# A change to a kernel

A Trainium2 kernel in Tile for eight cores. Each change is traced through the code before it is run; then its result is given, and at the end why.

## The inputs

From the reference program:

~~~python
D_MODEL = 2048
BATCH = 1
SEQ = 512
DEPTH = 1
GRID_W = 64
MIX_WIDTH = D_MODEL
CONV_WIDTH = MIX_WIDTH // 2
NA_HEADS = 16
NA_HEAD_DIM = (MIX_WIDTH - CONV_WIDTH) // NA_HEADS
NA_WIDTH = NA_HEADS * NA_HEAD_DIM
CONV_KERNEL = 31
WIN_ROWS_MAX = 8
WIN_COLS = 16
D_FF = 4 * D_MODEL
IN_COLS = 2 * CONV_WIDTH + 3 * NA_WIDTH
RMS_EPS = 1e-6
LN_EPS = 1e-5
NEG_INF = -1e30
kernel_name = "hybrid_conv_natten_encoder"
_drawn_inputs = setup_float32
def setup_float32(seed: int = 0) -> dict:
    key = jax.random.key(0)
    ks = jax.random.split(key, 16)
    f32 = jnp.float32
    x = jax.random.normal(ks[0], (BATCH, SEQ, D_MODEL), f32)
    w_in = jax.random.normal(ks[1], (DEPTH, D_MODEL, IN_COLS), f32) * D_MODEL ** -0.5
    w_dw = jax.random.normal(ks[2], (DEPTH, CONV_KERNEL, CONV_WIDTH), f32) * CONV_KERNEL ** -0.5
    b_dw = jax.random.normal(ks[3], (DEPTH, CONV_WIDTH), f32) * 0.01
    conv_ln_g = 1.0 + 0.05 * jax.random.normal(ks[4], (DEPTH, CONV_WIDTH), f32)
    conv_ln_b = 0.01 * jax.random.normal(ks[5], (DEPTH, CONV_WIDTH), f32)
    rpb = 0.02 * jax.random.normal(ks[6], (DEPTH, NA_HEADS, 2 * WIN_ROWS_MAX - 1, 2 * WIN_COLS - 1), f32)
    w_out = jax.random.normal(ks[7], (DEPTH, MIX_WIDTH, D_MODEL), f32) * MIX_WIDTH ** -0.5
    w_up = jax.random.normal(ks[8], (DEPTH, D_MODEL, D_FF), f32) * D_MODEL ** -0.5
    w_down = jax.random.normal(ks[9], (DEPTH, D_FF, D_MODEL), f32) * D_FF ** -0.5
    pre_mix_g = 1.0 + 0.05 * jax.random.normal(ks[10], (DEPTH, D_MODEL), f32)
    post_mix_g = 1.0 + 0.05 * jax.random.normal(ks[11], (DEPTH, D_MODEL), f32)
    pre_mlp_g = 1.0 + 0.05 * jax.random.normal(ks[12], (DEPTH, D_MODEL), f32)
    post_mlp_g = 1.0 + 0.05 * jax.random.normal(ks[13], (DEPTH, D_MODEL), f32)
    return {"x": x, "w_in": w_in, "w_dw": w_dw, "b_dw": b_dw, "conv_ln_g": conv_ln_g,
            "conv_ln_b": conv_ln_b, "rpb": rpb, "w_out": w_out, "w_up": w_up, "w_down": w_down,
            "pre_mix_g": pre_mix_g, "post_mix_g": post_mix_g, "pre_mlp_g": pre_mlp_g,
            "post_mlp_g": post_mlp_g}
def setup_float32(seed=0):
    import zlib
    import numpy as np
    out = dict(_drawn_inputs(seed))
    spreads = {}
    factors = {'b_dw': 4.321, 'conv_ln_b': 7.182, 'rpb': 8.0}
    for name, (base, spread) in spreads.items():
        noise = np.random.default_rng([zlib.crc32(name.encode()), seed]).standard_normal(out[name].shape)
        drawn = base * np.exp(spread * noise) if base else spread * noise
        out[name] = __import__('jax').numpy.asarray(drawn.astype(out[name].dtype))
    for name, factor in factors.items():
        out[name] = (out[name] * factor).astype(out[name].dtype)
    return out
def setup_inputs():
    return {k: jnp.asarray(v).astype(jnp.bfloat16) for k, v in setup_float32(0).items()}
~~~

## The kernel

This version passes the check below.

~~~python
from contextlib import ExitStack
from concourse import mybir
import concourse.bass as bass
from concourse.masks import make_identity
AX = ("core_a", "core_b", "hbm")
BF = mybir.dt.bfloat16
F32 = mybir.dt.float32
ALU = mybir.AluOpType
ACTF = mybir.ActivationFunctionType
AXX = mybir.AxisListType.X
GROUPS = [list(range(8))]
NEG = -1.0e30
def input_shard_spec():
    return {
        "x": (None, AX, None),
        "w_up": (None, None, AX),
        "w_down": (None, AX, None),
        "w_dw": (None, None, AX),
        "b_dw": (None, AX),
        "rpb": (None, AX, None, None),
    }
def kernel(tc, ins, outs):
    nc = tc.nc
    ins = {k: v[:] for k, v in ins.items()}
    out = outs[0]
    x, w_in, w_out = ins["x"][0], ins["w_in"][0], ins["w_out"][0]
    w_up, w_down = ins["w_up"][0], ins["w_down"][0]
    SYNC = mybir.DependencyInfo(mybir.DependencyClass.Sync, mybir.DependencyReason.DATA)
    ET = mybir.EngineType
    with (
        tc.tile_pool(name="sb", bufs=1) as sb,
        tc.tile_pool(name="wk", bufs=2) as wk,
        tc.tile_pool(name="ps", bufs=1, space=bass.MemoryType.PSUM) as ps,
        tc.tile_pool(name="dr", bufs=1, space=bass.MemoryType.DRAM) as dr,
        ExitStack() as stack,
    ):
        stack.enter_context(tc.manual_schedule(engines={ET.PE, ET.DVE, ET.Activation, ET.Pool, ET.SP}))
        hist = []
        def after(inst, *deps):
            for d in deps:
                tc.add_manual_dep(inst.ins, d.ins.name, SYNC, reason="order")
            return inst
        def load(dst, src, depth=4, dep=None):
            d = nc.sync.dma_start(dst, src)
            if len(hist) >= depth:
                after(d, hist[-depth])
            if dep is not None:
                after(d, dep)
            hist.append(d)
            return d
        def bank(i, shape, dt, name):
            return ps.tile(shape, dt, tag=f"b{i}", name=name)
        def bc(ap, shape, axis):
            return ap.unsqueeze(axis).broadcast_to(shape)
        def opened(stream, outs_, n):
            return tc.collective(replica_groups=GROUPS, shared_outs=outs_, sems=n, stream=stream)
        def send(cc, i, dst, src, **kw):
            inc = cc.remote_dma_broadcast_einops(dst, src, remote_sem=cc.sems[i], **kw)
            cc.wait_inc(cc.sems[i], inc, acquire=[dst])
        def gather(dst, src, stream, repeat="R p f -> S p R f", **kw):
            with tc.collective(replica_groups=GROUPS, shared_outs=[dst], sems=1, stream=stream) as cc:
                inc = cc.remote_dma_broadcast_einops(dst, src, remote_sem=cc.sems[0], **(({"repeat": repeat} if repeat else {}) | kw))
                cc.wait_inc(cc.sems[0], inc, acquire=[dst])
        xo = sb.tile([64, 2048], BF, name="xo")
        nc.sync.dma_start(xo[:, 0:1024], x[:, 0:1024])
        pva = sb.tile([16, 128], BF, name="pva")
        nc.scalar.dma_start(xo[:, 1024:2048], x[:, 1024:2048])
        nc.sync.dma_start(pva[:], ins["pre_mix_g"].rearrange("o (k p) -> (o k) p", p=128))
        woA = sb.tile([128, 4, 2048], BF, name="woA", tag="A")
        wot = [woA[:, 0:2], woA[:, 2:4]] + [sb.tile([128, 2, 2048], BF, name=f"wo{i}", tag=f"w{i}")[:] for i in range(6)]
        wo_v = w_out.rearrange("(k p) c -> p k c", p=128)
        def load_wo(k, hf):
            load(wot[k // 2][:, k % 2, 1024 * hf : 1024 * hf + 1024], wo_v[:, k, 1024 * hf : 1024 * hf + 1024])
        for hf in range(2):
            load_wo(8, hf)
        pid = nc.sync.partition_id()
        win = sb.tile([128, 16, 5, 128], BF, name="win", tag="B")
        win_v = w_in.rearrange("(k p) (s c) -> p k s c", p=128, s=5)
        def load_win(k0, k1, s, **kw):
            return load(win[:, k0:k1, s, :], win_v[:, k0:k1, s, bass.ds(pid * 128, 128)], **kw)
        wl = [[load_win(4 * p, 4 * p + 4, s, depth=5) for s in (2, 3, 4)] for p in range(4)]
        for s in (1, 0):
            for q in range(4):
                load_win(4 * q, 4 * q + 4, s)
        zpad = sb.tile([1, 16], BF, name="zpad")
        nc.vector.memset(zpad[:], 0.0)
        junk = sb.tile([128, 512], BF, name="junk")
        nc.vector.memset(junk[:], 0.0)
        ident = sb.tile([128, 128], BF, name="ident")
        make_identity(nc, ident[:])
        rpbd = dr.tile([946], BF, name="rpbd")
        nc.scalar.dma_start(rpbd[0:8].unsqueeze(0), zpad[:, 0:8])
        nc.scalar.dma_start(rpbd[938:946].unsqueeze(0), zpad[:, 8:16])
        nc.scalar.dma_start(rpbd[8:938], ins["rpb"].flatten())
        pv = sb.tile([80, 128], BF, name="pv")
        nc.scalar.dma_start(pv[48:79, :], ins["w_dw"][0])
        nc.scalar.dma_start(pv[79:80, :], ins["b_dw"])
        nc.scalar.dma_start(pv[0:16, :], ins["pre_mlp_g"].rearrange("o (k p) -> (o k) p", p=128))
        nc.scalar.dma_start(pv[16:32, :], ins["post_mix_g"].rearrange("o (k p) -> (o k) p", p=128))
        nc.scalar.dma_start(pv[32:40, :], ins["conv_ln_g"].rearrange("o (k p) -> (o k) p", p=128))
        nc.scalar.dma_start(pv[40:48, :], ins["conv_ln_b"].rearrange("o (k p) -> (o k) p", p=128))
        ones_f = sb.tile([128, 128], F32, name="ones_f")
        nc.vector.memset(ones_f[:], 1.0)
        eps6 = sb.tile([128, 1], F32, name="eps6")
        nc.vector.memset(eps6[:], 1e-6)
        onesm = sb.tile([128, 128], BF, name="onesm")
        nc.vector.memset(onesm[:], 1.0 / 1024)
        onesd = sb.tile([128, 128], BF, name="onesd")
        nc.vector.memset(onesd[:], 1.0 / 2048)
        nc.scalar.preload_act_table_set("natural_log_exp_and_others")
        warm = bank(6, [128, 512], F32, "warm")
        def warmup(n):
            for _ in range(n):
                nc.tensor.matmul(warm[:], junk[:, 0:128], junk[:], start=True, stop=True)
        warmup(5)
        gpp = bank(2, [128, 16], BF, "gpp")
        nc.tensor.transpose(gpp[:], pva[:], ident[0:16, 0:16])
        g_pre = sb.tile([128, 16], F32, name="g_pre")
        nc.vector.tensor_copy(g_pre[:], gpp[:])
        xop = [bank(b, [128, 4, 64], BF, f"xop{p}") for p, b in enumerate((5, 0, 1, 7))]
        xgo = sb.tile([128, 16, 64], BF, name="xgo")
        xg = [sb.tile([128, 8, 4, 64], BF, name=f"xg{p}", tag=f"C{p}") for p in range(4)]
        rb = sb.tile([128, 512], F32, name="rb", tag="rb")
        rbr = rb[:].rearrange("p (r n) -> p r n", r=8)
        xblk = ExitStack()
        xcc = xblk.enter_context(opened("x", [t_[:] for t_ in xg] + [rbr], 5))
        def send_x(p, *deps):
            sl = slice(4 * p, 4 * p + 4)
            ev = nc.vector.tensor_tensor(out=xgo[:, sl, :], in0=xop[p][:],
                                         in1=bc(g_pre[:, sl], [128, 4, 64], 2), op=ALU.mult)
            after(ev, *deps)
            send(xcc, p, xg[p][:].rearrange("p r k n -> p r (k n)"), xgo[:, sl, :].rearrange("p k n -> p (k n)"),
                 repeat="R p f -> S p R f")
        for p in range(4):
            for m in range(4 * p, 4 * p + 4):
                nc.tensor.transpose(xop[p][:, m % 4, :], xo[:, 128 * m : 128 * m + 128], ident[0:64, 0:64])
            if p < 2:
                send_x(p)
        warmup(7)
        Lr = sb.tile([128, 2, 249], BF, name="Lr")
        base = rpbd[:]
        flip = sb.tile([128, 128], BF, name="flip")
        nc.gpsimd.memset(flip[:], 0.0)
        nc.gpsimd.affine_select(out=flip[:], in_=flip[:], compare_op=ALU.not_equal, fill=1.0,
                                base=-127, pattern=[[1, 128]], channel_multiplier=1)
        msk = sb.tile([128, 3, 32], F32, name="msk")
        nc.gpsimd.memset(msk[:], 0.0)
        def keep(ap, n, step, base_, mult):
            nc.gpsimd.affine_select(out=ap, in_=ap, compare_op=ALU.is_ge, fill=NEG, base=base_,
                                    pattern=[[step, n]], channel_multiplier=mult)
        keep(msk[:, 0, :], 32, 8, 71, -1)
        keep(msk[:, 0, 16:32], 16, -8, 8 * (7 - 16), 1)
        keep(msk[:, 1, :], 32, 8, 7, -1)
        keep(msk[:, 1, :], 32, -8, 8 * 15, 1)
        keep(msk[:, 2, 0:16], 16, 8, 8 * (-16) + 71, -1)
        keep(msk[:, 2, 16:32], 16, -8, 8 * 7, 1)
        for h in range(2):
            nc.gpsimd.dma_start(
                Lr[:, h, :],
                bass.AP(base.tensor, base.offset + h * 465, [[1, 16], [31, 8], [1, 249]]),
            )
        send_x(2, wl[1][1])
        send_x(3)
        acc = {s: bank(b, [128, 512], F32, f"acc{s}") for s, b in ((2, 2), (3, 3), (4, 4))}
        def proj(s, ks):
            for k in ks:
                nc.tensor.matmul(acc[s][:].rearrange("p (r n) -> p r n", r=8), win[:, k, s, :],
                                 xg[k // 4][:, :, k % 4, :], start=k == 0, stop=k == 15)
        for s in (2, 3, 4):
            proj(s, range(0, 4))
        for s in (2, 3, 4):
            proj(s, range(4, 8))
        ss = sb.tile([64, 4], F32, name="ss")
        sqj = sb.tile([64, 1024], BF, name="sqj", tag="bm0")
        nc.scalar.activation(sqj[:], xo[:, 0:1024], ACTF.Square, accum_out=ss[:, 0:1])
        nc.scalar.activation(sqj[:], xo[:, 1024:2048], ACTF.Square, accum_out=ss[:, 1:2])
        nc.vector.tensor_tensor(out=ss[:, 2:3], in0=ss[:, 0:1], in1=ss[:, 1:2], op=ALU.add)
        rdg = sb.tile([64, 64], F32, name="rdg")
        nc.vector.tensor_scalar(out=rdg[:], in0=ident[0:64, 0:64], scalar1=ss[:, 2:3], scalar2=None, op0=ALU.mult)
        rbp = bank(6, [128, 64], F32, "rbp")
        nc.tensor.matmul(rbp[:], ones_f[0:64, :], rdg[:], start=True, stop=True)
        rbo = sb.tile([128, 64], F32, name="rbo")
        nc.scalar.activation(rbo[:], rbp[:], ACTF.Ln, scale=1.0 / 2048, bias=eps6[:])
        nc.scalar.activation(rbo[:], rbo[:], ACTF.Exp, scale=-0.5)
        nc.scalar.preload_act_table_set("exp_and_others")
        send(xcc, 4, rbr, rbo[:], repeat="R p f -> S p R f")
        xblk.close()
        xT = sb.tile([128, 16, 64], BF, name="xT")
        for p in range(4):
            nc.scalar.copy(xT[:, 4 * p : 4 * p + 4, :], xop[p][:])
        pvp = bank(7, [128, 80], BF, "pvp")
        nc.tensor.transpose(pvp[:, 0:80], pv[:], ident[0:80, 0:80])
        pvt = sb.tile([128, 80], F32, name="pvt")
        nc.vector.tensor_copy(pvt[:], pvp[:, 0:80])
        g_mlp, g_post = pvt[:, 0:16], pvt[:, 16:32]
        ln_g, ln_b, wdw_t, bdw_t = pvt[:, 32:40], pvt[:, 40:48], pvt[:, 48:79], pvt[:, 79:80]
        Lps = bank(1, [128, 2, 249], F32, "Lps")
        nc.tensor.matmul(Lps[:].rearrange("p a b -> p (a b)"), flip[:], Lr[:].rearrange("p a b -> p (a b)"),
                         start=True, stop=True)
        Lf = sb.tile([128, 2, 264], F32, name="Lf", tag="Lf")
        nc.gpsimd.memset(Lf[:], 0.0)
        nc.vector.tensor_copy(Lf[:, :, 0:249], Lps[:])
        bm = [sb.tile([128, 3, 256], F32, name=f"bm{h}", tag=f"bm{h}") for h in range(2)]
        for h in range(2):
            for kind, shift in ((0, 8), (1, 0), (2, -8)):
                lo = max(0, -shift)
                hi = min(32, 32 - shift)
                dst = bm[h][:, kind, :].rearrange("p (c r) -> p c r", r=8)
                lf = Lf[:, h, 0:248].rearrange("p (r c) -> p c r", c=31)
                n_main = min(hi, 31 - shift)
                nc.gpsimd.tensor_tensor(
                    out=dst[:, lo:n_main, :],
                    in0=lf[:, lo + shift : n_main + shift, :],
                    in1=msk[:, kind, lo:n_main].unsqueeze(2).broadcast_to([128, n_main - lo, 8]),
                    op=ALU.add,
                )
                if n_main < hi:
                    lf1 = Lf[:, h, 1:249].rearrange("p (r c) -> p c r", c=31)
                    nc.gpsimd.tensor_tensor(
                        out=dst[:, n_main:hi, :],
                        in0=lf1[:, n_main + shift - 1 : hi + shift - 1, :],
                        in1=msk[:, kind, n_main:hi].unsqueeze(2).broadcast_to([128, hi - n_main, 8]),
                        op=ALU.add,
                    )
                if lo > 0:
                    nc.gpsimd.memset(dst[:, 0:lo, :], NEG)
                if hi < 32:
                    nc.gpsimd.memset(dst[:, hi:32, :], NEG)
        i32 = sb.tile([128, 32], BF, name="i32")
        nc.vector.tensor_copy(i32[:], ident[:, 0:32])
        for b in range(1, 4):
            nc.vector.tensor_tensor(out=i32[:], in0=i32[:], in1=ident[:, 32 * b : 32 * b + 32], op=ALU.add)
        dg = sb.tile([128, 31, 32], BF, name="dg")
        wdh = sb.tile([128, 31], F32, name="wdh")
        nc.vector.tensor_scalar(out=wdh[:], in0=wdw_t, scalar1=0.5, scalar2=None, op0=ALU.mult)
        nc.gpsimd.tensor_tensor(
            out=dg[:], in0=i32[:].unsqueeze(1).broadcast_to([128, 31, 32]),
            in1=wdh[:].unsqueeze(2).broadcast_to([128, 31, 32]), op=ALU.mult)
        up = sb.tile([128, 544], BF, name="up")
        nc.gpsimd.memset(up[:], 0.0)
        for s in (2, 3, 4):
            proj(s, range(8, 12))
        for s in (2, 3, 4):
            proj(s, range(12, 16))
        qkv = {}
        for s in (2, 3, 4):
            qkv[s] = sb.tile([128, 512], BF, name=f"qkv{s}")
            cr = lambda a: a.rearrange("p (r c) -> p r c", r=8)
            nc.vector.tensor_tensor(out=qkv[s][:].rearrange("p (c r) -> p r c", r=8), in0=cr(acc[s][:]), in1=cr(rb[:]),
                                    op=ALU.mult)
        qT, kT, vT = qkv[2], qkv[3], qkv[4]
        acc[1] = bank(5, [128, 512], F32, "acc1")
        acc[0] = bank(6, [128, 512], F32, "acc0")
        wins = (0, 64, 192, 256)
        kinds = (0, 1, 1, 2)
        vblk = ((0, 1), (4, 5), (5, 6), (2, 3))
        yatt = sb.tile([128, 8, 64], BF, name="yatt")
        sc_banks = ((2, 3), (4, 1))
        pT_banks = (7, 0, 7, 0)
        o_banks = (2, 3)
        pn = {}
        spsd = {}
        sxd = {}
        proj(1, range(0, 10))
        def scores(jp, h):
            sps = bank(sc_banks[jp][h], [128, 2, 256], F32, "sps")
            for jj in range(2):
                j = 2 * jp + jj
                nc.tensor.matmul(sps[:, jj, :], qT[64 * h : 64 * h + 64, 128 * j : 128 * j + 128],
                                 kT[64 * h : 64 * h + 64, wins[j] : wins[j] + 256], start=True, stop=True)
            spsd[jp, h] = sps
        def soft_a(jp, h):
            sps = spsd[jp, h]
            S = wk.tile([128, 2, 256], F32, name="S")
            nmx = wk.tile([128, 2], F32, name="nmx", bufs=4)
            sm = wk.tile([128, 2], F32, name="sm", bufs=4)
            pe = wk.tile([128, 2, 256], BF, name="pe")
            for jj in range(2):
                nc.vector.scalar_tensor_tensor(out=S[:, jj, :], in0=sps[:, jj, :], scalar=0.125,
                                               in1=bm[h][:, kinds[2 * jp + jj], :], op0=ALU.mult, op1=ALU.add)
            nc.vector.tensor_reduce(out=nmx[:], in_=S[:], axis=AXX, op=ALU.max, negate=True)
            for jj in range(2):
                nc.scalar.activation(pe[:, jj, :], S[:, jj, :], ACTF.Exp, bias=nmx[:, jj : jj + 1],
                                     accum_out=sm[:, jj : jj + 1])
            sxd[jp, h] = (pe, sm)
        def soft_b(jp, h):
            pe, sm = sxd[jp, h]
            rs = wk.tile([128, 2], F32, name="rs", bufs=4)
            pnt = wk.tile([128, 2, 256], BF, name="pnt", bufs=4)
            nc.vector.reciprocal(rs[:], sm[:])
            for jj in range(2):
                nc.vector.tensor_scalar(out=pnt[:, jj, :], in0=pe[:, jj, :], scalar1=rs[:, jj : jj + 1],
                                        scalar2=None, op0=ALU.mult)
            pn[jp, h] = pnt
        scores(0, 0)
        scores(0, 1)
        scores(1, 0)
        proj(1, range(10, 16))
        vps = bank(0, [128, 7, 128], BF, "vps")
        for i, st in enumerate((0, 128, 256, 384, 64, 192, 320)):
            nc.tensor.transpose(vps[:, i, :], vT[:, st : st + 128], ident[:])
        scores(1, 1)
        def pv_tile(j):
            jp, jj = j // 2, j % 2
            if jj == 0:
                opsd[jp] = bank(o_banks[jp], [128, 2, 128], F32, "ops")
            ptp = bank(pT_banks[j], [128, 2, 2, 128], BF, "ptp")
            for h in range(2):
                for kb in range(2):
                    nc.tensor.transpose(ptp[:, h, kb, :], pn[jp, h][:, jj, 128 * kb : 128 * kb + 128], ident[:])
            pT = wk.tile([128, 2, 2, 128], BF, name="pT")
            nc.scalar.copy(pT[:], ptp[:])
            return pT
        def pv_mm(j, pT):
            jp, jj = j // 2, j % 2
            ops = opsd[jp]
            for kb in range(2):
                for h in range(2):
                    nc.tensor.matmul(ops[64 * h : 64 * h + 64, jj, :],
                                     vn[:, vblk[j][kb], 64 * h : 64 * h + 64], pT[:, h, kb, :],
                                     start=kb == 0, stop=kb == 1)
        def pv_out(jp):
            nc.vector.tensor_copy(yatt[:, :, 32 * jp : 32 * jp + 32].rearrange("p r c -> p c r"),
                                  opsd[jp][:].rearrange("p j (c r) -> p (j c) r", r=8))
        opsd = {}
        proj(0, range(0, 13))
        soft_a(0, 0)
        soft_a(0, 1)
        vn = sb.tile([128, 7, 128], BF, name="vn")
        nc.scalar.copy(vn[:], vps[:])
        soft_b(0, 0)
        soft_a(1, 0)
        gsc = sb.tile([128, 512], F32, name="gsc", tag="gsc")
        nc.vector.tensor_tensor(out=gsc[:], in0=acc[1][:], in1=rb[:], op=ALU.mult)
        th = sb.tile([128, 512], F32, name="th", tag="th")
        nc.scalar.activation(th[:], gsc[:], ACTF.Tanh, scale=0.5)
        soft_b(0, 1)
        soft_a(1, 1)
        thr = sb.tile([128, 512], F32, name="thr", tag="asc")
        nc.vector.scalar_tensor_tensor(out=thr[:], in0=th[:], scalar=1.0, in1=rb[:], op0=ALU.add, op1=ALU.mult)
        p0 = pv_tile(0)
        p1 = pv_tile(1)
        proj(0, range(13, 16))
        nc.vector.tensor_tensor(out=up[:, 15:527], in0=acc[0][:], in1=thr[:], op=ALU.mult)
        soft_b(1, 0)
        soft_b(1, 1)
        pv_mm(0, p0)
        pv_mm(1, p1)
        pv_out(0)
        cb = [bank(b, [128, 512], F32, f"cb{i}") for i, b in enumerate((5, 6, 4, 1))]
        def conv_taps(rounds):
            for s in rounds:
                for c in range(4):
                    j = 4 * s + c
                    if j >= 31:
                        continue
                    for i in range(4):
                        nc.tensor.matmul(cb[i][32 * c : 32 * c + 32, :], dg[32 * i : 32 * i + 32, j, :],
                                         up[32 * i : 32 * i + 32, j : j + 512], start=s == 0, stop=(j + 4 >= 31),
                                         tile_position=(32 * i, 32 * c))
        conv_taps(range(0, 5))
        p2_ = pv_tile(2)
        p3_ = pv_tile(3)
        conv_taps(range(5, 8))
        pv_mm(2, p2_)
        pv_mm(3, p3_)
        ra = sb.tile([128, 8, 64], BF, name="ra")
        U = sb.tile([128, 2, 8, 64], BF, name="U")
        yblk = ExitStack()
        ycc = yblk.enter_context(opened("y", [ra[:], U[:, 0, :, :]], 2))
        csl = [wk.tile([128, 512], BF, name="cs", bufs=4) for _ in range(4)]
        pv_out(1)
        send(ycc, 0, ra[:], yatt[:], rearrange="R P S F -> S P R F")
        nc.scalar.copy(csl[1][:], cb[1][:])
        nc.vector.tensor_copy(csl[0][:], cb[0][:])
        nc.scalar.copy(csl[3][:], cb[3][:])
        nc.vector.tensor_copy(csl[2][:], cb[2][:])
        cv = bank(0, [128, 512], F32, "cv")
        for i in (1, 0, 3, 2):
            nc.tensor.matmul(cv[32 * i : 32 * i + 32, :], i32[:], csl[i][:], start=True, stop=True)
        yc = sb.tile([128, 8, 64], BF, name="yc")
        nc.vector.tensor_scalar(out=yc[:].rearrange("p s n -> p (s n)"), in0=cv[:], scalar1=bdw_t, scalar2=None, op0=ALU.add)
        send(ycc, 1, U[:, 0, :, :], yc[:], rearrange="R P S F -> S P R F")
        yblk.close()
        hr = [sb.tile([128, 8, 4, 64], BF, name=f"hr{p}", tag=f"C{p}") for p in range(4)]
        hblk = ExitStack()
        hcc = hblk.enter_context(opened("h", [t_[:] for t_ in hr], 4))
        nc.scalar.preload_act_table_set("natural_log_exp_and_others")
        order = list(range(8, 16)) + [4, 5, 6, 7, 0, 1, 2, 3]
        for k in order:
            for hf in range(2):
                if k != 8:
                    load_wo(k, hf)
        wu = sb.tile([128, 16, 1024], BF, name="wu")
        wu_v = w_up.rearrange("(k p) c -> p k c", p=128)
        for k in range(4):
            load(wu[:, k, :], wu_v[:, k, :])
        gpm = sb.tile([128, 256], BF, name="gpm")
        gsrc = ins["post_mlp_g"]
        nc.gpsimd.dma_start(gpm[:], bass.AP(gsrc.tensor, gsrc.offset, [[256, 8], [0, 16], [1, 256]]))
        xg2 = sb.tile([128, 16, 64], BF, name="xg2")
        nc.gpsimd.tensor_tensor(out=xg2[:], in0=xT[:], in1=bc(g_mlp, [128, 16, 64], 2), op=ALU.mult)
        g12 = sb.tile([128, 16], F32, name="g12")
        nc.gpsimd.tensor_tensor(out=g12[:], in0=g_mlp, in1=g_post, op=ALU.mult)
        lnh = sb.tile([128, 16], F32, name="lnh")
        nc.gpsimd.tensor_scalar(out=lnh[:], in0=pvt[:, 32:48], scalar1=0.5, scalar2=None, op0=ALU.mult)
        mx = [bank(b, [128, 8, 64], F32, f"mx{i}") for i, b in enumerate((2, 3))]
        rc = sb.tile([128, 8, 64], BF, name="rc")
        def mixmm(ks, ms=range(16)):
            for k in ks:
                rhs = ra[:, k - 8, :] if k >= 8 else rc[:, k, :]
                for m in ms:
                    nc.tensor.matmul(mx[m // 8][:, m % 8, :], wot[k // 2][:, k % 2, 128 * m : 128 * m + 128], rhs,
                                     start=(k == order[0] and m % 8 == 0), stop=(k == order[-1]), skip_group_check=True)
        mixmm(range(8, 11))
        u = U[:, 0, :, :]
        nc.scalar.activation(U[:, 1, 0:4, :], u[:, 0:4, :], ACTF.Square)
        nc.vector.tensor_tensor(out=U[:, 1, 4:8, :], in0=u[:, 4:8, :], in1=u[:, 4:8, :], op=ALU.mult)
        st = bank(0, [128, 2, 64], F32, "st")
        for R in range(8):
            nc.tensor.matmul(st[:], onesm[:], U[:, :, R, :], start=R == 0, stop=R == 7)
        mixmm(range(11, 16))
        mv = sb.tile([128, 2, 64], F32, name="mv")
        nc.vector.tensor_copy(mv[:], st[:])
        var = sb.tile([128, 64], F32, name="var")
        nc.vector.tensor_tensor(out=var[:], in0=mv[:, 0, :], in1=mv[:, 0, :], op=ALU.mult)
        nc.vector.tensor_tensor(out=var[:], in0=mv[:, 1, :], in1=var[:], op=ALU.subtract)
        nc.vector.tensor_scalar(out=var[:], in0=var[:], scalar1=0.0, scalar2=1e-5, op0=ALU.max, op1=ALU.add)
        rstd = sb.tile([128, 64], F32, name="rstd")
        nc.scalar.activation(rstd[:], var[:], ACTF.Ln)
        nc.scalar.activation(rstd[:], rstd[:], ACTF.Exp, scale=-0.5)
        n1 = sb.tile([128, 8, 64], F32, name="n1", tag="gsc")
        hh = sb.tile([128, 8, 64], F32, name="hh", tag="th")
        tt = sb.tile([128, 8, 64], F32, name="tt", tag="asc")
        nc.vector.tensor_tensor(out=n1[:], in0=u, in1=bc(mv[:, 0, :], [128, 8, 64], 1), op=ALU.subtract)
        nc.scalar.preload_act_table_set("exp_and_others")
        halves = (slice(4, 8), slice(0, 4))
        fl = lambda a: a.rearrange("p a b -> p (a b)")
        for hs in halves:
            nc.vector.tensor_tensor(out=n1[:, hs, :], in0=n1[:, hs, :], in1=bc(lnh[:, hs], [128, 4, 64], 2), op=ALU.mult)
        for hs in halves:
            nc.vector.tensor_tensor(out=hh[:, hs, :], in0=n1[:, hs, :], in1=bc(rstd[:], [128, 4, 64], 1), op=ALU.mult)
            nc.vector.tensor_tensor(out=hh[:, hs, :], in0=hh[:, hs, :],
                                    in1=bc(lnh[:, 8 + hs.start : 8 + hs.stop], [128, 4, 64], 2), op=ALU.add)
            nc.scalar.activation(tt[:, hs, :], hh[:, hs, :], ACTF.Tanh)
        for hs in halves:
            nc.vector.scalar_tensor_tensor(out=fl(rc[:, hs, :]), in0=fl(tt[:, hs, :]), scalar=1.0, in1=fl(hh[:, hs, :]),
                                           op0=ALU.add, op1=ALU.mult)
        nc.scalar.preload_act_table_set("natural_log_exp_and_others")
        mixmm([4, 5, 6, 7])
        sqm = sb.tile([128, 16, 64], BF, name="sqm", tag="Lf")
        mG = sb.tile([128, 16, 64], BF, name="mG", tag="mG")
        mg1 = sb.tile([128, 16, 64], BF, name="mg1", tag="rb")
        msb = bank(0, [128, 64], F32, "msb")
        for q in range(4):
            mixmm([0, 1, 2, 3], range(4 * q, 4 * q + 4))
            sl, bsl = slice(4 * q, 4 * q + 4), slice(4 * (q % 2), 4 * (q % 2) + 4)
            nc.scalar.activation(sqm[:, sl, :], mx[q // 2][:, bsl, :], ACTF.Square)
            nc.vector.tensor_tensor(out=mG[:, sl, :], in0=mx[q // 2][:, bsl, :],
                                    in1=bc(g12[:, sl], [128, 4, 64], 2), op=ALU.mult)
            if q > 0:
                for m in range(4 * q - 4, 4 * q):
                    nc.tensor.matmul(msb[:], onesd[:], sqm[:, m, :], start=m == 0, stop=False)
        for m in range(12, 16):
            nc.tensor.matmul(msb[:], onesd[:], sqm[:, m, :], start=False, stop=m == 15)
        r1 = sb.tile([128, 64], F32, name="r1")
        nc.scalar.activation(r1[:], msb[:], ACTF.Ln, bias=eps6[:])
        nc.scalar.activation(r1[:], r1[:], ACTF.Exp, scale=-0.5)
        hT = sb.tile([128, 16, 64], BF, name="hT", tag="bm0")
        for p in range(4):
            sl = slice(4 * p, 4 * p + 4)
            nc.vector.tensor_tensor(out=hT[:, sl, :], in0=mG[:, sl, :], in1=bc(r1[:], [128, 4, 64], 1), op=ALU.mult)
            hp = nc.vector.tensor_tensor(out=hT[:, sl, :], in0=hT[:, sl, :], in1=xg2[:, sl, :], op=ALU.add)
            send(hcc, p, hr[p][:].rearrange("p r k n -> p r (k n)"), hT[:, sl, :].rearrange("p k n -> p (k n)"),
                 repeat="R p f -> S p R f")
            if p == 0:
                h0 = hp
        hblk.close()
        for k in range(4, 16):
            load(wu[:, k, :], wu_v[:, k, :], dep=h0 if k == 4 else None)
        wdB = sb.tile([128, 4, 2048], BF, name="wdB", tag="B")
        wdt = [wdB[:, 0:2], wdB[:, 2:4]]
        wd_v = w_down.rearrange("(k p) c -> p k c", p=128)
        wd2 = [sb.tile([128, 2, 2048], BF, name=f"wd{i}", tag=f"w{i}") for i in range(2)]
        wdt += [w[:] for w in wd2]
        for k in range(8):
            load(wdt[k // 2][:, k % 2, :], wd_v[:, k, :])
        for i in range(2):
            nc.vector.tensor_tensor(out=mg1[:, 8 * i : 8 * i + 8, :], in0=mx[i][:],
                                    in1=bc(g_post[:, 8 * i : 8 * i + 8], [128, 8, 64], 2), op=ALU.mult)
        x1 = sb.tile([128, 16, 64], BF, name="x1", tag="bm1")
        nc.vector.tensor_tensor(out=mg1[:], in0=mg1[:], in1=bc(r1[:], [128, 16, 64], 1), op=ALU.mult)
        nc.vector.tensor_tensor(out=x1[:], in0=mg1[:], in1=xT[:], op=ALU.add)
        i16 = sb.tile([128, 16], BF, name="i16")
        nc.gpsimd.tensor_copy(i16[:], ident[:, 0:16])
        for b in range(1, 8):
            nc.gpsimd.tensor_tensor(out=i16[:], in0=i16[:], in1=ident[:, 16 * b : 16 * b + 16], op=ALU.add)
        blkf = sb.tile([128, 128], F32, name="blkf")
        nc.gpsimd.tensor_scalar(out=blkf[:].rearrange("p (a b) -> p a b", a=8),
                                in0=bc(i16[:], [128, 8, 16], 1),
                                scalar1=1.0 / 2048, scalar2=None, op0=ALU.mult)
        ft = sb.tile([128, 8, 4, 8, 16], BF, name="ft", tag="A")
        f = [ft[:, c] for c in range(8)]
        def up_half(g, banks):
            ub = [bank(b, [128, 512], F32, f"ub{b}") for b in banks]
            for k in range(16):
                for c in range(4):
                    nc.tensor.matmul(ub[c][:], wu[:, k, 128 * (4 * g + c) : 128 * (4 * g + c) + 128],
                                     hr[k // 4][:, :, k % 4, :], start=k == 0, stop=k == 15)
            for c in range(4):
                rl = wk.tile([128, 512], BF, name="rl")
                nc.scalar.activation(rl[:], ub[c][:], ACTF.Relu)
                rv = rl[:].rearrange("p (o t i) -> p o t i", o=8, t=4)
                nc.vector.tensor_tensor(out=f[4 * g + c].rearrange("p t o i -> p o t i"), in0=rv, in1=rv, op=ALU.mult)
        up_half(0, (4, 5, 6, 1))
        x1n = sb.tile([64, 2048], BF, name="x1n", tag="w4")
        for half in range(2):
            xnp = bank((0, 7)[half], [64, 8, 128], BF, "xnp")
            for m in range(8):
                nc.tensor.transpose(xnp[:, m, :], x1[:, 8 * half + m, :], ident[:])
            nc.vector.tensor_copy(x1n[:, 1024 * half : 1024 * half + 1024], xnp[:])
        x1d = dr.tile([64, 2048], BF, name="x1d")
        nc.sync.dma_start(x1d[:], x1n[:])
        xn = sb.tile([128, 4, 256], BF, name="xn")
        for j in range(8):
            nc.sync.dma_start(xn[16 * j : 16 * j + 16, :, :],
                              x1d[:].rearrange("(t i) (j f) -> j i t f", t=4, j=8)[j])
        up_half(1, (2, 3, 4, 5))
        s2 = sb.tile([128, 4], F32, name="s2")
        sqj2 = sb.tile([128, 256], BF, name="sqj2")
        for t in range(4):
            nc.scalar.activation(sqj2[:], xn[:, t, :], ACTF.Square, accum_out=s2[:, t : t + 1])
        e4 = sb.tile([128, 4], F32, name="e4")
        def second_norm():
            p2 = bank(7, [128, 4], F32, "p2")
            nc.tensor.matmul(p2[:], blkf[:], s2[:], start=True, stop=True)
            m2 = sb.tile([128, 4], F32, name="m2")
            nc.vector.tensor_scalar(out=m2[:], in0=p2[:], scalar1=1e-6, scalar2=None, op0=ALU.add)
            nc.vector.scalar_tensor_tensor(out=e4[:], in0=m2[:], scalar=1e-6, in1=m2[:], op0=ALU.mult, op1=ALU.mult)
        rsdd, y0d, evd, outs_done = {}, {}, {}, {}
        fsd = {}
        def tail_a(t):
            rsd = rsdd[t]
            fs = wk.tile([128, 4], F32, name="fs")
            sqf = wk.tile([128, 256], BF, name="sqf")
            y0 = wk.tile([128, 256], F32, name="y0", bufs=1)
            fsd[t] = (fs, y0, nc.scalar.activation(sqf[:], rsd[:], ACTF.Square, accum_out=fs[:, 0:1]))
            nc.vector.tensor_tensor(out=y0[:], in0=rsd[:], in1=gpm[:], op=ALU.mult)
        def tail_b(t):
            fs, y0, _ = fsd[t]
            fp = bank(0, [128, 1], F32, "fp")
            nc.tensor.matmul(fp[:], blkf[:], fs[:, 0:1], start=True, stop=True)
            nc.scalar.activation(fs[:, 1:2], fp[:], ACTF.Ln, bias=e4[:, t : t + 1])
            nc.scalar.activation(fs[:, 2:3], fs[:, 1:2], ACTF.Exp, scale=-0.5)
            fin = wk.tile([128, 256], BF, name="fin")
            nc.vector.scalar_tensor_tensor(out=fin[:], in0=y0[:], scalar=fs[:, 2:3], in1=xn[:, t, :],
                                           op0=ALU.mult, op1=ALU.add)
            ev = sb.tile([128, 2048], BF, name="ev", tag=f"w{4 + t % 2}")
            evd[t] = ev
            if t < 3:
                gather(ev[:], fin[:], "fin", repeat="R (j i) f -> S (R i) (j f)", sizes={"j": 8, "i": 16})
            else:
                for h in range(2):
                    gather(ev[:, 1024 * h : 1024 * h + 1024], fin[64 * h : 64 * h + 64, :], f"fin{h}",
                           repeat="R (j i) f -> S (R i) (j f)", sizes={"j": 4, "i": 16})
        out_v = out[0].rearrange("(o t i) d -> t o i d", o=8, t=4)
        def write(t, dep=None):
            ev = evd[t]
            for h in range(1 if t < 3 else 2):
                cs = slice(0, 2048) if t < 3 else slice(1024 * h, 1024 * h + 1024)
                d = nc.sync.dma_start(out_v[t][:, :, cs], ev[:, cs])
                if dep is not None:
                    after(d, dep)
        nb = 0
        for t in range(4):
            part = sb.tile([128, 2048], BF, name="part", tag=f"w{2 + t % 2}")
            rsd = wk.tile([128, 256], BF, name="rsd")
            rsdd[t] = rsd
            for n in range(4):
                db = bank((6, 1, 2, 3, 4, 5)[nb % 6], [128, 512], F32, "db")
                nb += 1
                for k in range(8):
                    nc.tensor.matmul(db[:], f[k][:, t, :, :].rearrange("p o i -> p (o i)"),
                                     wdt[k // 2][:, k % 2, 512 * n : 512 * n + 512], start=k == 0, stop=k == 7)
                if n == 2 and t > 0:
                    tail_b(t - 1)
                    if t < 3:
                        write(t - 1)
                nc.vector.tensor_copy(part[:, 512 * n : 512 * n + 256], db[:, 0:256])
                nc.scalar.copy(part[:, 512 * n + 256 : 512 * n + 512], db[:, 256:512])
                if n % 2 == 1 or t == 3:
                    c0 = 512 * n if t == 3 else 512 * (n - 1)
                    j = (512 * (n + 1) - c0) // 256
                    src = part[:, c0 : 512 * (n + 1)]
                    dst = rsd[c0 // 16 : c0 // 16 + 16 * j, :]
                    with tc.collective(replica_groups=GROUPS, shared_outs=[dst], shared_ins=[src], sems=1,
                                       stream=f"rs{n}") as cc:
                        inc = cc.remote_dma_broadcast_einops(dst, src, remote_sem=cc.sems[0],
                                                             reduce="R (S i) (j f) -> S (j i) f", op=ALU.add,
                                                             sizes={"S": 8, "i": 16, "j": j})
                        cc.wait_inc(cc.sems[0], inc, acquire=[dst], acquire_for_writing=[src])
                if n == 0 and t == 0:
                    second_norm()
                if n == 1 and t > 0:
                    tail_a(t - 1)
        tail_a(3)
        write(2, fsd[3][2])
        tail_b(3)
        write(3)
~~~

## The check

Each version is built for the chip and then run in the instruction-level simulator with its race detector on. The run must end, and the outputs must be finite and agree with the reference within bounds. A version can fail by a data race, a semaphore race, a deadlock, NaN or inf, wrong values, a read of memory that it has not written, or a refusal by the build. The simulator fills memory that was never written with NaN and refuses most reads of bytes that still belong to an earlier tile. Tile gives a tile its slot at its first write; tiles of one tag take their slots in the order in which the code first writes them, while other ready work may be reordered; a deadlock over slots is found when the kernel is built. The race detector takes semaphore waits and drains, with what follows from them, as order. Queue order serves between TensorE's matmuls and transposes, except in the row-tile case below; on another engine it does not order a compute instruction's write after an earlier compute instruction's read, whatever the distance. It also counts as data races, when nothing orders them, two engines on one PSUM bank and 32-partition quadrant, reads included; two matmuls from different row tiles of one tiling mode into one bank and quadrant; and two Pool instructions in which different Q7 cores both read or both write the same 16 partitions, the cores being counted from each operand's start partition. A wait on an engine's compute instruction covers its earlier compute instructions. Most reads of SBUF or PSUM bytes last written under another tensor's name are refused, padding included.

## Change 1, to the kernel above

~~~diff
--- before.py
+++ after.py
@@ -71,17 +71,12 @@
         wo_v = w_out.rearrange("(k p) c -> p k c", p=128)
         def load_wo(k, hf):
             load(wot[k // 2][:, k % 2, 1024 * hf : 1024 * hf + 1024], wo_v[:, k, 1024 * hf : 1024 * hf + 1024])
-        for hf in range(2):
-            load_wo(8, hf)
         pid = nc.sync.partition_id()
         win = sb.tile([128, 16, 5, 128], BF, name="win", tag="B")
         win_v = w_in.rearrange("(k p) (s c) -> p k s c", p=128, s=5)
         def load_win(k0, k1, s, **kw):
             return load(win[:, k0:k1, s, :], win_v[:, k0:k1, s, bass.ds(pid * 128, 128)], **kw)
-        wl = [[load_win(4 * p, 4 * p + 4, s, depth=5) for s in (2, 3, 4)] for p in range(4)]
-        for s in (1, 0):
-            for q in range(4):
-                load_win(4 * q, 4 * q + 4, s)
+        wl = [[load_win(0, 4, 2), load_win(0, 4, 3)]]
         zpad = sb.tile([1, 16], BF, name="zpad")
         nc.vector.memset(zpad[:], 0.0)
         junk = sb.tile([128, 512], BF, name="junk")
@@ -131,12 +126,22 @@
             after(ev, *deps)
             send(xcc, p, xg[p][:].rearrange("p r k n -> p r (k n)"), xgo[:, sl, :].rearrange("p k n -> p (k n)"),
                  repeat="R p f -> S p R f")
+            return ev
         for p in range(4):
             for m in range(4 * p, 4 * p + 4):
                 nc.tensor.transpose(xop[p][:, m % 4, :], xo[:, 128 * m : 128 * m + 128], ident[0:64, 0:64])
             if p < 2:
-                send_x(p)
-        warmup(7)
+                sx = send_x(p)
+            if p == 0:
+                wl[0].append(load_win(0, 4, 4, dep=sx))
+        warmup(6)
+        wl += [[load_win(4 * p, 4 * p + 4, s, depth=5) for s in (2, 3, 4)] for p in range(1, 4)]
+        for s in (1, 0):
+            for q in range(4):
+                load_win(4 * q, 4 * q + 4, s)
+        xT = sb.tile([128, 16, 64], BF, name="xT")
+        for p in range(4):
+            nc.scalar.copy(xT[:, 4 * p : 4 * p + 4, :], xop[p][:])
         Lr = sb.tile([128, 2, 249], BF, name="Lr")
         base = rpbd[:]
         flip = sb.tile([128, 128], BF, name="flip")
@@ -185,9 +190,6 @@
         nc.scalar.preload_act_table_set("exp_and_others")
         send(xcc, 4, rbr, rbo[:], repeat="R p f -> S p R f")
         xblk.close()
-        xT = sb.tile([128, 16, 64], BF, name="xT")
-        for p in range(4):
-            nc.scalar.copy(xT[:, 4 * p : 4 * p + 4, :], xop[p][:])
         pvp = bank(7, [128, 80], BF, "pvp")
         nc.tensor.transpose(pvp[:, 0:80], pv[:], ident[0:80, 0:80])
         pvt = sb.tile([128, 80], F32, name="pvt")
@@ -261,7 +263,6 @@
         pn = {}
         spsd = {}
         sxd = {}
-        proj(1, range(0, 10))
         def scores(jp, h):
             sps = bank(sc_banks[jp][h], [128, 2, 256], F32, "sps")
             for jj in range(2):
@@ -292,10 +293,12 @@
                 nc.vector.tensor_scalar(out=pnt[:, jj, :], in0=pe[:, jj, :], scalar1=rs[:, jj : jj + 1],
                                         scalar2=None, op0=ALU.mult)
             pn[jp, h] = pnt
+        proj(1, range(0, 2))
         scores(0, 0)
         scores(0, 1)
+        proj(1, range(2, 6))
         scores(1, 0)
-        proj(1, range(10, 16))
+        proj(1, range(6, 16))
         vps = bank(0, [128, 7, 128], BF, "vps")
         for i, st in enumerate((0, 128, 256, 384, 64, 192, 320)):
             nc.tensor.transpose(vps[:, i, :], vT[:, st : st + 128], ident[:])
@@ -347,39 +350,45 @@
         pv_mm(0, p0)
         pv_mm(1, p1)
         pv_out(0)
-        cb = [bank(b, [128, 512], F32, f"cb{i}") for i, b in enumerate((5, 6, 4, 1))]
-        def conv_taps(rounds):
-            for s in rounds:
+        cbt = {b: bank(b, [128, 2, 256], F32, f"cb{b}") for b in (5, 6, 4, 1)}
+        cb = [[cbt[b][:, i % 2, :] for b in ((5, 6)[i // 2], (4, 1)[i // 2])] for i in range(4)]
+        csl = [wk.tile([128, 512], BF, name="cs", bufs=4) for _ in range(4)]
+        def conv_taps(hf):
+            for s in range(8):
                 for c in range(4):
                     j = 4 * s + c
                     if j >= 31:
                         continue
                     for i in range(4):
-                        nc.tensor.matmul(cb[i][32 * c : 32 * c + 32, :], dg[32 * i : 32 * i + 32, j, :],
-                                         up[32 * i : 32 * i + 32, j : j + 512], start=s == 0, stop=(j + 4 >= 31),
-                                         tile_position=(32 * i, 32 * c))
-        conv_taps(range(0, 5))
+                        nc.tensor.matmul(cb[i][hf][32 * c : 32 * c + 32, :], dg[32 * i : 32 * i + 32, j, :],
+                                         up[32 * i : 32 * i + 32, j + 256 * hf : j + 256 * hf + 256], start=s == 0 and i % 2 == 0,
+                                         stop=(j + 4 >= 31), tile_position=(32 * i, 32 * c), skip_group_check=True)
+        def conv_out(hf):
+            for i in (0, 2):
+                nc.vector.tensor_copy(csl[i][:, 256 * hf : 256 * hf + 256], cb[i][hf][:])
+                nc.scalar.copy(csl[i + 1][:, 256 * hf : 256 * hf + 256], cb[i + 1][hf][:])
+        conv_taps(0)
         p2_ = pv_tile(2)
         p3_ = pv_tile(3)
-        conv_taps(range(5, 8))
+        conv_out(0)
+        conv_taps(1)
         pv_mm(2, p2_)
         pv_mm(3, p3_)
         ra = sb.tile([128, 8, 64], BF, name="ra")
         U = sb.tile([128, 2, 8, 64], BF, name="U")
         yblk = ExitStack()
         ycc = yblk.enter_context(opened("y", [ra[:], U[:, 0, :, :]], 2))
-        csl = [wk.tile([128, 512], BF, name="cs", bufs=4) for _ in range(4)]
         pv_out(1)
         send(ycc, 0, ra[:], yatt[:], rearrange="R P S F -> S P R F")
-        nc.scalar.copy(csl[1][:], cb[1][:])
-        nc.vector.tensor_copy(csl[0][:], cb[0][:])
-        nc.scalar.copy(csl[3][:], cb[3][:])
-        nc.vector.tensor_copy(csl[2][:], cb[2][:])
-        cv = bank(0, [128, 512], F32, "cv")
-        for i in (1, 0, 3, 2):
-            nc.tensor.matmul(cv[32 * i : 32 * i + 32, :], i32[:], csl[i][:], start=True, stop=True)
+        conv_out(1)
+        cv = bank(0, [128, 2, 256], F32, "cv")
         yc = sb.tile([128, 8, 64], BF, name="yc")
-        nc.vector.tensor_scalar(out=yc[:].rearrange("p s n -> p (s n)"), in0=cv[:], scalar1=bdw_t, scalar2=None, op0=ALU.add)
+        for hf in range(2):
+            for i in range(4):
+                nc.tensor.matmul(cv[32 * i : 32 * i + 32, hf, :], i32[:], csl[i][:, 256 * hf : 256 * hf + 256],
+                                 start=hf == 0, stop=hf == 1, skip_group_check=True)
+        nc.vector.tensor_scalar(out=yc[:].rearrange("p s n -> p (s n)"), in0=cv[:].rearrange("p a b -> p (a b)"),
+                                scalar1=bdw_t, scalar2=None, op0=ALU.add)
         send(ycc, 1, U[:, 0, :, :], yc[:], rearrange="R P S F -> S P R F")
         yblk.close()
         hr = [sb.tile([128, 8, 4, 64], BF, name=f"hr{p}", tag=f"C{p}") for p in range(4)]
@@ -389,8 +398,7 @@
         order = list(range(8, 16)) + [4, 5, 6, 7, 0, 1, 2, 3]
         for k in order:
             for hf in range(2):
-                if k != 8:
-                    load_wo(k, hf)
+                load_wo(k, hf)
         wu = sb.tile([128, 16, 1024], BF, name="wu")
         wu_v = w_up.rearrange("(k p) c -> p k c", p=128)
         for k in range(4):
@@ -404,19 +412,19 @@
         nc.gpsimd.tensor_tensor(out=g12[:], in0=g_mlp, in1=g_post, op=ALU.mult)
         lnh = sb.tile([128, 16], F32, name="lnh")
         nc.gpsimd.tensor_scalar(out=lnh[:], in0=pvt[:, 32:48], scalar1=0.5, scalar2=None, op0=ALU.mult)
-        mx = [bank(b, [128, 8, 64], F32, f"mx{i}") for i, b in enumerate((2, 3))]
+        mx = [bank(b, [128, 4, 64], F32, f"mx{i}") for i, b in enumerate((2, 3, 7, 4))]
         rc = sb.tile([128, 8, 64], BF, name="rc")
         def mixmm(ks, ms=range(16)):
             for k in ks:
                 rhs = ra[:, k - 8, :] if k >= 8 else rc[:, k, :]
                 for m in ms:
-                    nc.tensor.matmul(mx[m // 8][:, m % 8, :], wot[k // 2][:, k % 2, 128 * m : 128 * m + 128], rhs,
-                                     start=(k == order[0] and m % 8 == 0), stop=(k == order[-1]), skip_group_check=True)
+                    nc.tensor.matmul(mx[m // 4][:, m % 4, :], wot[k // 2][:, k % 2, 128 * m : 128 * m + 128], rhs,
+                                     start=(k == order[0] and m % 4 == 0), stop=(k == order[-1]), skip_group_check=True)
         mixmm(range(8, 11))
         u = U[:, 0, :, :]
         nc.scalar.activation(U[:, 1, 0:4, :], u[:, 0:4, :], ACTF.Square)
         nc.vector.tensor_tensor(out=U[:, 1, 4:8, :], in0=u[:, 4:8, :], in1=u[:, 4:8, :], op=ALU.mult)
-        st = bank(0, [128, 2, 64], F32, "st")
+        st = bank(5, [128, 2, 64], F32, "st")
         for R in range(8):
             nc.tensor.matmul(st[:], onesm[:], U[:, :, R, :], start=R == 0, stop=R == 7)
         mixmm(range(11, 16))
@@ -447,16 +455,16 @@
             nc.vector.scalar_tensor_tensor(out=fl(rc[:, hs, :]), in0=fl(tt[:, hs, :]), scalar=1.0, in1=fl(hh[:, hs, :]),
                                            op0=ALU.add, op1=ALU.mult)
         nc.scalar.preload_act_table_set("natural_log_exp_and_others")
-        mixmm([4, 5, 6, 7])
+        mixmm([4, 5, 6, 7, 0, 1])
         sqm = sb.tile([128, 16, 64], BF, name="sqm", tag="Lf")
         mG = sb.tile([128, 16, 64], BF, name="mG", tag="mG")
         mg1 = sb.tile([128, 16, 64], BF, name="mg1", tag="rb")
-        msb = bank(0, [128, 64], F32, "msb")
+        msb = bank(1, [128, 64], F32, "msb")
         for q in range(4):
-            mixmm([0, 1, 2, 3], range(4 * q, 4 * q + 4))
-            sl, bsl = slice(4 * q, 4 * q + 4), slice(4 * (q % 2), 4 * (q % 2) + 4)
-            nc.scalar.activation(sqm[:, sl, :], mx[q // 2][:, bsl, :], ACTF.Square)
-            nc.vector.tensor_tensor(out=mG[:, sl, :], in0=mx[q // 2][:, bsl, :],
+            mixmm([2, 3], range(4 * q, 4 * q + 4))
+            sl = slice(4 * q, 4 * q + 4)
+            nc.scalar.activation(sqm[:, sl, :], mx[q][:], ACTF.Square)
+            nc.vector.tensor_tensor(out=mG[:, sl, :], in0=mx[q][:],
                                     in1=bc(g12[:, sl], [128, 4, 64], 2), op=ALU.mult)
             if q > 0:
                 for m in range(4 * q - 4, 4 * q):
@@ -485,9 +493,9 @@
         wdt += [w[:] for w in wd2]
         for k in range(8):
             load(wdt[k // 2][:, k % 2, :], wd_v[:, k, :])
-        for i in range(2):
-            nc.vector.tensor_tensor(out=mg1[:, 8 * i : 8 * i + 8, :], in0=mx[i][:],
-                                    in1=bc(g_post[:, 8 * i : 8 * i + 8], [128, 8, 64], 2), op=ALU.mult)
+        for q in range(4):
+            nc.vector.tensor_tensor(out=mg1[:, 4 * q : 4 * q + 4, :], in0=mx[q][:],
+                                    in1=bc(g_post[:, 4 * q : 4 * q + 4], [128, 4, 64], 2), op=ALU.mult)
         x1 = sb.tile([128, 16, 64], BF, name="x1", tag="bm1")
         nc.vector.tensor_tensor(out=mg1[:], in0=mg1[:], in1=bc(r1[:], [128, 16, 64], 1), op=ALU.mult)
         nc.vector.tensor_tensor(out=x1[:], in0=mg1[:], in1=xT[:], op=ALU.add)
@@ -512,10 +520,10 @@
                 nc.scalar.activation(rl[:], ub[c][:], ACTF.Relu)
                 rv = rl[:].rearrange("p (o t i) -> p o t i", o=8, t=4)
                 nc.vector.tensor_tensor(out=f[4 * g + c].rearrange("p t o i -> p o t i"), in0=rv, in1=rv, op=ALU.mult)
-        up_half(0, (4, 5, 6, 1))
+        up_half(0, (5, 6, 1, 0))
         x1n = sb.tile([64, 2048], BF, name="x1n", tag="w4")
         for half in range(2):
-            xnp = bank((0, 7)[half], [64, 8, 128], BF, "xnp")
+            xnp = bank((7, 4)[half], [64, 8, 128], BF, "xnp")
             for m in range(8):
                 nc.tensor.transpose(xnp[:, m, :], x1[:, 8 * half + m, :], ident[:])
             nc.vector.tensor_copy(x1n[:, 1024 * half : 1024 * half + 1024], xnp[:])
@@ -525,14 +533,14 @@
         for j in range(8):
             nc.sync.dma_start(xn[16 * j : 16 * j + 16, :, :],
                               x1d[:].rearrange("(t i) (j f) -> j i t f", t=4, j=8)[j])
-        up_half(1, (2, 3, 4, 5))
+        up_half(1, (2, 3, 7, 4))
         s2 = sb.tile([128, 4], F32, name="s2")
         sqj2 = sb.tile([128, 256], BF, name="sqj2")
         for t in range(4):
             nc.scalar.activation(sqj2[:], xn[:, t, :], ACTF.Square, accum_out=s2[:, t : t + 1])
         e4 = sb.tile([128, 4], F32, name="e4")
         def second_norm():
-            p2 = bank(7, [128, 4], F32, "p2")
+            p2 = bank(0, [128, 4], F32, "p2")
             nc.tensor.matmul(p2[:], blkf[:], s2[:], start=True, stop=True)
             m2 = sb.tile([128, 4], F32, name="m2")
             nc.vector.tensor_scalar(out=m2[:], in0=p2[:], scalar1=1e-6, scalar2=None, op0=ALU.add)
~~~

### Trace

1. Hunks in order.
 - Early `load_wo(8, hf)` pair removed; w_in loads cut to `load_win(0, 4, 2)` and `load_win(0, 4, 3)`.
 - `send_x` returns `ev`; the third load gets `dep=sx`; `warmup(7)` becomes 6; remaining loads follow; the four `xT` copies move up from after `xblk.close()`.
 - `proj(1, ...)` split as 0-2, 2-6, 6-16 around `scores`.
 - Conv: `cbt` holds four tiles `[128, 2, 256]` F32 in banks 5, 6, 4, 1; `cb[i][hf]` are views; `conv_taps(hf)`, `conv_out(hf)`; `csl` allocated earlier; `cv` in two column halves of bank 0.
 - `load_wo(k, hf)` for every k.
 - `mx` becomes four tiles `[128, 4, 64]` in banks 2, 3, 7, 4; `st` goes to 5, `msb` to 1; `mixmm` split 4-7,0,1 then 2,3.
 - `mg1` over four quarters; `up_half(0)` banks 5, 6, 1, 0; `xnp` banks 7, 4; `up_half(1)` banks 2, 3, 7, 4; `p2` bank 0.

2. Loads. Is every block of `win` still loaded? p=0 gives s=2, 3 and then 4 inside the loop; `range(1, 4)` gives nine more; s=1, 0 give eight. All 20 blocks are there. `send_x(2, wl[1][1])` comes after `wl +=`, and `wl[1][1]` is k 4-8, s=3. The default `depth=4` finds `hist` of length 0, 1, 2 on the first three calls, so no index is missing.

3. Can `load_win(0, 4, 4, dep=sx)` close a cycle? It waits on the VectorE product of `xop[0]` and `g_pre`. Those need the transposes of `xo` and `pva`, whose DMAs are issued before it on sync and scalar. Nothing upstream needs the held load. `send_x(2)` waits on `wl[1][1]`, behind it, after `send_x(0)`. No cycle.

4. `load_wo(8)`: `wot[4]` is `w2`, read first in `mixmm(range(8, 11))`, after the loop that now loads it. `order` starts with 8, so its two halves are the first of that loop. Closed.

5. `xT` copies. They read `xop[p]` after its transposes, on ScalarE; `send_x` reads the same banks on VectorE, and Tile orders two engines within one tile. For p=2 VectorE waits for a load while the ScalarE copy precedes it in code; the copy needs only the transposes. `Lps` in bank 1 and `pvp` in bank 7 still come after both readers. Bank 5 for `acc[1]` follows `xop[0]`'s readers.

6. Split `proj(1, ...)`: k = 0-1, 2-5, 6-15, with `start=k == 0` and `stop=k == 15`. The scores between them go to banks 2, 3, 4, not bank 5, so the group in bank 5 keeps its bits. Complete.

7. Conv taps, by hand. The views: i=0 gives `cbt[5][:, 0, :]` and `cbt[4][:, 0, :]`; i=1 gives `cbt[5][:, 1, :]` and `cbt[4][:, 1, :]`; i=2 and 3 share banks 6 and 1 likewise. Each tile is 2*256*4 = 2048 bytes, one bank.
 At hf=0, s=0, c=0, j=0 the code issues
 `nc.tensor.matmul(cb[i][hf][32 * c : 32 * c + 32, :], ...` with `tile_position=(32 * i, 32 * c)`:
 - i=0: row tile 0, column tile 0, bank 5, partitions 0-31, columns 0-255.
 - i=1: row tile 32, column tile 0, bank 5, partitions 0-31, columns 256-511.
 - i=2 and i=3: row tiles 64 and 96, both bank 6, partitions 0-31.

8. Do the flags work, given order? `start=s == 0 and i % 2 == 0` clears bank 5, quadrant c, at i=0; i=1 then finds clear bits in its columns and overwrites. At s=1 both accumulate. That is the Trainium skill's first idiom for disjoint columns, so in issue order the sums would be right.

9. Is there anything that holds the i=1 matmul until the i=0 matmul is done? Both are TensorE instructions in the same 32x32 tiling mode, in adjacent queue slots, from different row tiles. The skill's page "PSUM — Partial Sum Buffer" says different row tiles cannot access the same bank at the same time and that software has to synchronise them; two such writes into one bank × quadrant raise the collision, or give silently wrong sums in narrow cases. Queue order serves between TensorE instructions except across row tiles of one tiling mode in one bank and quadrant, which is exactly this pair. Tile adds queue order only for two TensorE instructions, and disjoint columns do not help, since the unit is bank and quadrant. The code has no `after` call, drain or foreign engine's wait between i=0 and i=1.
 The old layout gave `cb[i]` bank (5, 6, 4, 1)[i], one bank per row tile, so no two row tiles met.

10. Does the pair recur? Middle trip s=4, c=1, j=17: i=0 and i=1 write bank 5, partitions 32-63; i=2 and i=3 write bank 6. Last trip s=7, c=2, j=30: same banks, partitions 64-95; c=3 gives j=31 and is skipped. With hf=1 the same happens in banks 4 and 1. The conflict stands on every trip.

11. `up` slices at hf=1, j=30: 286 to 542, within 544. `conv_out` reads each half of bank 5 on VectorE and ScalarE; Tile orders same-bank pairs within a tensor. `csl` has four buffers for four tiles. In bounds.

12. `cv`: hf=0 with `start` in each quadrant clears that quadrant; hf=1 without start lands on columns 256-511 whose bits are clear and overwrites. K is 128, so a single row tile. Values would be right.

13. `mx`: m=0, 4, 8, 12 at k=8 clear banks 2, 3, 7, 4; later m find clear bits. Bank 7 was last `ptp`, bank 4 `cbt[4]`, both read out beforehand. `st` in 5 and `msb` in 1 follow `conv_out` reads. The k set 4-7, 0, 1, 2, 3 ends at `order[-1]`=3. `up_half(0)` takes 0 after `cv`, 1 after `msb`; `xnp` takes 7 and 4 after the `mg1` reads; `up_half(1)` follows the `xnp` copies; `p2` follows ub0 in bank 0. No slot cycle appears.

14. Weighing. Everything traced for slots, loads and accumulation flags closes. What remains is step 9: row tiles 0 and 32 into one bank and quadrant with nothing between, as certain on every schedule as the issue order itself. The build has no evident reason to refuse the operands, so the forecast is that the race detector stops the run at the first conv taps with a PSUM bank conflict, before any value is compared.

Verdict before the run: it fails with a data race (chance of passing: 4 in 100).

### Result

The version failed with a data race.

~~~text
concourse.bass_interp.WorkerRaceCondition: Worker process crashed during simulation: 1 (exit code 1), 2 (exit code 1), 3 (exit code 1), 4 (exit code 1), 5 (exit code 1), 6 (exit code 1), 7 (exit code 1), 8 (exit code 1)
Worker 1 raised bass_rust.PsumBankConflict: PSUM bank conflict (core 0): PE WRITE(cb5_513) and the earlier PE WRITE(cb5_513) both use PSUM bank 2, partitions 0-31, and nothing orders them: the earlier instruction is PE instruction #285 and engine PE is only synchronized with PE instructions through #267. PSUM collision: two Tensor Engine matmuls from different row tiles (stationary operands at SBUF partitions 0 and 32, tiling mode 32x32) write the same PSUM bank quadrant (partitions 0-31 and 0-31) without ordering. The PE array runs different row tiles of one tiling mode concurrently; on trn2  [cut]
Prior Instruction I-521 :  PE Matmult wait:S[DVE_88]>=44 out=[dt.float32@cb5_513_set:[[512, 32], [1, 256]]] in=[dt.bfloat16@up_337_set:[[544, 32], [1, 256]], dt.bfloat16@dg_333_set:[[992, 32], [1, 32]]] start_tensor_calc=True stop_tensor_calc=False tile_size=(32, 32) tile_position=(0, 0) ldweights=False  layer=timed_kernel
Current Instruction I-522 :  PE Matmult out=[dt.float32@cb5_513_set+256:[[512, 32], [1, 256]]] in=[dt.bfloat16@up_337_set+17408:[[544, 32], [1, 256]], dt.bfloat16@dg_333_set+31744:[[992, 32], [1, 32]]] start_tensor_calc=False stop_tensor_calc=False tile_size=(32, 32) tile_position=(32, 0) ldweights=False  layer=timed_kernel
Prior Instruction Traceback:
File "kernel.py", line 370, in kernel
conv_taps(0)
File "kernel.py", line 363, in conv_taps
nc.tensor.matmul(cb[i][hf][32 * c : 32 * c + 32, :], dg[32 * i : 32 * i + 32, j, :],
~~~

## Trying a fix

Step 9 found this: I-521 and I-522 are its i=0 and i=1 matmuls, row tiles 0 and 32, writing `cb5` columns 0-255 and 256-511, partitions 0-31. The repair gives each row tile its own bank, with both column halves inside it and its own opening `start`.

~~~diff
--- before.py
+++ after.py
@@ -352,5 +352,5 @@
         pv_out(0)
         cbt = {b: bank(b, [128, 2, 256], F32, f"cb{b}") for b in (5, 6, 4, 1)}
-        cb = [[cbt[b][:, i % 2, :] for b in ((5, 6)[i // 2], (4, 1)[i // 2])] for i in range(4)]
+        cb = [[cbt[b][:, hf, :] for hf in range(2)] for b in (5, 6, 4, 1)]
         csl = [wk.tile([128, 512], BF, name="cs", bufs=4) for _ in range(4)]
         def conv_taps(hf):
@@ -362,5 +362,5 @@
                     for i in range(4):
                         nc.tensor.matmul(cb[i][hf][32 * c : 32 * c + 32, :], dg[32 * i : 32 * i + 32, j, :],
-                                         up[32 * i : 32 * i + 32, j + 256 * hf : j + 256 * hf + 256], start=s == 0 and i % 2 == 0,
+                                         up[32 * i : 32 * i + 32, j + 256 * hf : j + 256 * hf + 256], start=s == 0,
                                          stop=(j + 4 >= 31), tile_position=(32 * i, 32 * c), skip_group_check=True)
         def conv_out(hf):
~~~

Row tiles 0, 32, 64 and 96 now write tags 5, 6, 4 and 1 in both passes, so no two meet. The second pass clears written-bits over the first half too, but not its data, and that group is finished. The new risk is that `conv_taps(1)` writes banks which `conv_out(0)` reads; Tile orders those pairs, and no wait circle appears. A fault hidden in the moved `mx` or `xT` banks remains possible, but steps 5 and 13 hold. Chance of passing: 89 in 100.

The patched version passed the check.

The pass confirms that one bank per row tile removes the conflict, and that the half-width taps, `conv_out` and the two-part `cv` agree with the reference; the patched version was not run on a chip. The patch cures the fault. It gives up the change's separate banks for the two halves: `conv_taps(1)` now writes each bank that `conv_out(0)` reads, so its first matmuls there wait for those copies.

## Why change 1 failed

The deciding rule is on the Trainium skill's page "PSUM — Partial Sum Buffer": different row tiles of one tiling mode run concurrently and must not write one bank and quadrant unordered. Before the change, one bank per row tile protected these lines. The fault is real on the chip as well: the page reports error 1004 measured for such writes at four or more fp32 columns per matmul, and here there are 256. This kernel on a chip: not run.

The trace in hindsight. The forecast was right. Step 9 decided it, with step 7 supplying the bank, partitions and row tiles, and step 8 rightly kept the written-bit arithmetic apart from the ordering. Recounted: 20 `win` blocks, 2048 bytes per `cbt` tile, j=17 at s=4, c=1, and slice end 542 hold. The patched version keeps the load, `xT`, `proj`, `mx`, `cv` and bank-rotation hunks, so its pass supports steps 2 to 6, 12 and 13 in the simulator. Of step 11 it bears out the `up` slices and the `csl` buffers, but not two engines reading halves of one bank: each conv bank now has one reading engine.

To carry over. When a change moves accumulators of row-tiled matmuls between PSUM banks, list bank and quadrant for each row tile: two row tiles of one tiling mode in one bank and quadrant collide even at disjoint columns with correct start flags, unless something orders them.
